# A change to a kernel

A Trainium2 kernel in Tile for eight cores. Each change is traced through the code before it is run; then its result is given, and at the end why.

## The inputs

From the reference program:

~~~python
D_MODEL = 4096
BATCH = 1
SEQ = 256
DEPTH = 1
HEAD_DIM = 128
N_HEADS = D_MODEL // HEAD_DIM
N_HEADS_A = N_HEADS // 2
N_HEADS_B = N_HEADS - N_HEADS_A
D_A = N_HEADS_A * HEAD_DIM
D_B = N_HEADS_B * HEAD_DIM
D_MIX = D_A + D_B
DILATED_PATTERNS = ((128, 1), (512, 4), (2048, 16))
Q_BLOCK = 128
NSA_KV_HEADS = 2
NSA_GROUP = N_HEADS_B // NSA_KV_HEADS
D_KV_B = NSA_KV_HEADS * HEAD_DIM
CMP_BLOCK = 32
CMP_STRIDE = 16
CMP_HIDDEN = 2 * HEAD_DIM
SLC_BLOCK = 64
SLC_TOP = 16
SLC_LOCAL = 2
WIN_B = 512
NORM_EPS = 1e-6
kernel_name = 'hybrid_dilated_nsa_block'
_drawn_inputs = setup_float32
def setup_float32(seed: int = 0) -> dict:
    key = jax.random.key(0)
    ks = jax.random.split(key, 14)
    d_in = sum(_in_widths())
    f = CMP_BLOCK * HEAD_DIM
    nrm = jax.random.normal
    return {
        'x': nrm(ks[0], (BATCH, SEQ, D_MODEL), jnp.float32),
        'norm_g': 1.0 + 0.02 * nrm(ks[1], (DEPTH, D_MODEL), jnp.float32),
        'w_in': nrm(ks[2], (DEPTH, D_MODEL, d_in), jnp.float32) * D_MODEL ** -0.5,
        'cmp_k_pe': 0.1 * nrm(ks[3], (DEPTH, CMP_BLOCK, HEAD_DIM), jnp.float32),
        'cmp_k_w1': nrm(ks[4], (DEPTH, f, CMP_HIDDEN), jnp.float32) * f ** -0.5,
        'cmp_k_w2': nrm(ks[5], (DEPTH, CMP_HIDDEN, HEAD_DIM), jnp.float32) * CMP_HIDDEN ** -0.5,
        'cmp_v_pe': 0.1 * nrm(ks[6], (DEPTH, CMP_BLOCK, HEAD_DIM), jnp.float32),
        'cmp_v_w1': nrm(ks[7], (DEPTH, f, CMP_HIDDEN), jnp.float32) * f ** -0.5,
        'cmp_v_w2': nrm(ks[8], (DEPTH, CMP_HIDDEN, HEAD_DIM), jnp.float32) * CMP_HIDDEN ** -0.5,
        'out_g_a': 1.0 + 0.02 * nrm(ks[9], (DEPTH, D_A), jnp.float32),
        'out_g_b': 1.0 + 0.02 * nrm(ks[10], (DEPTH, D_B), jnp.float32),
        'w_out': nrm(ks[11], (DEPTH, D_MIX, D_MODEL), jnp.float32) * D_MIX ** -0.5,
        'final_g': 1.0 + 0.02 * nrm(ks[12], (D_MODEL,), jnp.float32),
    }
def setup_float32(seed=0):
    import zlib
    import numpy as np
    out = dict(_drawn_inputs(seed))
    spreads = {}
    factors = {'norm_g': 3.205,
     'cmp_k_pe': 8.0,
     'out_g_a': 30.867,
     'out_g_b': 32.096,
     'final_g': 8.297,
     'cmp_v_pe': 5.465}
    for name, (base, spread) in spreads.items():
        noise = np.random.default_rng([zlib.crc32(name.encode()), seed]).standard_normal(out[name].shape)
        drawn = base * np.exp(spread * noise) if base else spread * noise
        out[name] = jnp.asarray(drawn.astype(out[name].dtype))
    for name, factor in factors.items():
        out[name] = (out[name] * factor).astype(out[name].dtype)
    return out
def setup_inputs():
    return {k: jnp.asarray(v).astype(jnp.bfloat16) for k, v in setup_float32(0).items()}
~~~

## The kernel

This version passes the check below.

~~~python
import math
import numpy as np
import concourse.bass as bass
from concourse import mybir
from concourse.libnrt import PhysicalAddress, get_dma_mask_from_physical, logical_to_physical_core_id
F32 = mybir.dt.float32
BF16 = mybir.dt.bfloat16
ALU = mybir.AluOpType
ACT = mybir.ActivationFunctionType
AX = mybir.AxisListType
ET = mybir.EngineType
NEG = -1.0e30
EPS = 1e-6
QA, KA, VA, ZA, QB, KV, ZB, GB = 0, 2048, 4096, 6144, 8192, 10240, 11776, 13824
CORES = ("core_a", "core_b", "hbm")
def input_shard_spec():
    return {
        "x": (None, None, CORES),
        "norm_g": (None, CORES),
        "cmp_k_pe": (None, CORES, None),
        "cmp_k_w1": (None, CORES, None),
        "cmp_v_pe": (None, CORES, None),
        "cmp_v_w1": (None, CORES, None),
        "out_g_a": (None, CORES),
        "out_g_b": (None, CORES),
        "w_out": (None, None, CORES),
        "final_g": (CORES,),
    }
def _slopes():
    sl = (2.0 ** (-8.0 * np.arange(1, 17) / 16)).astype(np.float32).reshape(8, 1, 2)
    return np.ascontiguousarray(np.broadcast_to(sl, (8, 128, 2)))
def kernel(tc, ins, outs):
    nc = tc.nc
    x, w_in, w_out, out = ins["x"], ins["w_in"], ins["w_out"], outs[0]
    sl_np = _slopes()
    sl_d = nc.inline_tensor(sl_np, name="slope_const")
    pe_, dve, act, pool, sp = nc.tensor, nc.vector, nc.scalar, nc.gpsimd, nc.sync
    groups = [list(range(8))]
    with (
        tc.sbuf_pool(name="sb", bufs=1) as sb,
        tc.sbuf_pool(name="wp", bufs=33) as wp,
        tc.sbuf_pool(name="tmp", bufs=3) as tp,
        tc.psum_pool(name="ps", bufs=8) as pp,
        tc.manual_schedule(),
    ):
        def bank(dt=F32):
            t = pp.tile([128, 512 if dt == F32 else 1024], dt, name="bank", tag="bank")
            return t
        xn = sb.tile([128, 2, 512], BF16, name="xn")
        ng = sb.tile([128, 4], BF16, name="ng")
        x_s = [sb.tile([128, 130 if p == 3 else 128], F32, name=f"x_s{p}") for p in range(4)]
        x_all = [sb.tile([128, 8, 130 if p == 3 else 128], F32, name=f"x_all{p}") for p in range(4)]
        idf = sb.tile([128, 128], F32, name="idf")
        idb = sb.tile([128, 128], BF16, name="idb")
        onesb = sb.tile([128, 128], BF16, name="onesb")
        rows = sb.tile([12, 128], BF16, name="rows")
        cols = sb.tile([128, 12], F32, name="cols")
        mA = sb.tile([128, 384], F32, name="mA")
        mC = sb.tile([128, 2, 15], F32, name="mC")
        cend = sb.tile([128, 2, 15], F32, name="cend")
        rvis = sb.tile([128, 2], F32, name="rvis")
        slp = sb.tile([128, 2], F32, name="slp")
        jrow = sb.tile([128, 384], F32, name="jrow")
        mB = sb.tile([128, 384], F32, name="mB")
        biasA = sb.tile([128, 2, 384], F32, name="biasA")
        biasB = sb.tile([128, 2, 384], F32, name="biasB")
        biasC = sb.tile([128, 2, 30], F32, name="biasC")
        warm = sb.tile([128, 512], BF16, name="warm")
        rr = sb.tile([128, 2], F32, name="rr")
        mhalf = sb.tile([128, 2], F32, name="mhalf")
        R = sb.tile([128, 256], F32, name="R")
        gates = sb.tile([128, 2, 6], F32, name="gates")
        w1 = sb.tile([128, 2, 4, 256], BF16, name="w1")
        w2 = sb.tile([128, 2, 2, 128], BF16, name="w2")
        gfin = sb.tile([128, 512], BF16, name="gfin")
        kv_s = sb.tile([128, 2, 192], BF16, name="kv_s")
        kv_all = sb.tile([128, 2, 1536], BF16, name="kv_all")
        kvg = sb.tile([128, 2, 4, 128], BF16, name="kvg")
        kwT = sb.tile([128, 2, 256], BF16, name="kwT")
        cT = sb.tile([128, 2, 2, 272], BF16, name="cT")
        rl = sb.tile([128, 2, 4, 30], BF16, name="rl")
        h_s = sb.tile([128, 120], F32, name="h_s")
        h_all = sb.tile([128, 8, 120], F32, name="h_all")
        kcmpT = sb.tile([128, 15], BF16, name="kcmpT")
        vcmp = sb.tile([128, 128], BF16, name="vcmp")
        qbT = sb.tile([128, 2, 256], BF16, name="qbT")
        qaT = sb.tile([128, 2, 256], BF16, name="qaT")
        kaT = sb.tile([128, 2, 256], BF16, name="kaT")
        va = sb.tile([128, 2, 256], BF16, name="va")
        I32 = mybir.dt.int32
        cntA, dist, dmod = biasA[:, 1, :], biasA[:, 0, :].bitcast(I32), biasB[:].bitcast(I32)
        oT = sb.tile([128, 4, 256], F32, name="oT")
        hitA = oT[:].rearrange("p a c -> p (a c)")[:, 0:384]
        y_s = [sb.tile([128, 130], F32, name=f"y_s{i}") for i in range(4)]
        y_all = [sb.tile([128, 8, 130], F32, name=f"y_all{i}") for i in range(4)]
        rab = sb.tile([128, 2, 2], F32, name="rab")
        tmpo = sb.tile([128, 2, 512], F32, name="tmpo")
        u_s = [sb.tile([128, 258], F32, name=f"u_s{i}") for i in range(2)]
        u_all = [sb.tile([128, 8, 258], F32, name=f"u_all{i}") for i in range(2)]
        shared = [t[:] for t in x_all] + [kv_all[:], h_all[:]] + [t[:] for t in y_all] + [t[:] for t in u_all]
        with tc.collective(replica_groups=groups, shared_outs=shared, sems=14) as cc:
            dve.memset(warm[:], 0.0)
            pool.memset(idf[:], 1.0)
            pool.affine_select(out=idf[:], in_=idf[:], pattern=[[-1, 128]], compare_op=ALU.is_equal,
                               fill=0.0, base=0, channel_multiplier=1)
            pool.tensor_copy(idb[:], idf[:])
            def after(inst, first, reason):
                tc.add_manual_dep(
                    inst.ins, first.ins.name,
                    mybir.DependencyInfo(mybir.DependencyClass.Sync, mybir.DependencyReason.DATA),
                    reason=reason)
            last = []
            DEPTH = 4
            def dma(out_ap, in_ap, paced=True):
                d = sp.dma_start(out=out_ap, in_=in_ap)
                if paced:
                    if len(last) >= DEPTH:
                        after(d, last[-DEPTH], "pace")
                    last.append(d)
                return d
            def kslice(t, i):
                return t.rearrange("(r q p) c -> q p r c", q=4, p=128)[i // 2, :, 4 * (i % 2):4 * (i % 2) + 4, :]
            def wtile():
                return wp.tile([128, 4, 262], BF16, name="wc", tag="wc")
            def wload(c0, i):
                t = wtile()
                dma(t[:, :, 0:256], kslice(w_in[0, :, bass.ds(c0, 256)], i))
                return t
            gcol = ins["norm_g"][0, :].rearrange("(k p) -> p k", p=128)
            act.dma_start(out=ng[:, 0:1], in_=gcol[:, 0:1])
            apid = act.partition_id()
            sp.dma_start(out=xn[:, :, 0:128], in_=x[0, :, 0:128].rearrange("(t p) c -> p t c", p=128))
            sp.dma_start(out=xn[:, :, 128:512], in_=x[0, :, 128:512].rearrange("(t p) c -> p t c", p=128))
            pid = sp.partition_id()
            vpid = dve.partition_id()
            others = {ET.SP: sp.snap((pid + 7) >> 3)}
            vhalf = nc.s_assert_within(vpid >> 2, 0, 1, skip_runtime_bounds_check_because="core index is below 8")
            p256 = sp.snap(pid * 256)
            p192 = sp.snap(pid * 192 + KV)
            wA = [[wtile()], [], [], []]
            last.append(act.dma_start(out=wA[0][0][:, :, 0:256],
                                      in_=kslice(w_in[0, :, bass.ds(act.snap(apid * 192 + KV), 256)], 0)))
            act.dma_start(out=rows[0:2, :], in_=ins["out_g_a"][0, :].rearrange("(k p) -> k p", p=128))
            act.dma_start(out=rows[2:4, :], in_=ins["out_g_b"][0, :].rearrange("(k p) -> k p", p=128))
            act.dma_start(out=rows[4:8, :], in_=ins["cmp_k_pe"][0, :, :])
            act.dma_start(out=rows[8:12, :], in_=ins["cmp_v_pe"][0, :, :])
            qb0 = wtile()
            qsrc = kslice(w_in[0, :, bass.ds(p256 + QB, 256)], 0)
            dma(qb0[:, 0:2, 0:256], qsrc[:, 0:2, :], False)
            sp.dma_start(out=ng[:, 1:4], in_=gcol[:, 1:4])
            wbank = bank()
            def warmup(n):
                for _ in range(n):
                    pe_.matmul(wbank[:], warm[:, 0:128], warm[:], start=True, stop=True)
            warmup(4)
            def xpiece(p):
                tx = bank(BF16)
                for tt in range(2):
                    pe_.transpose(tx[:, tt * 128:(tt + 1) * 128], xn[:, tt, p * 128:(p + 1) * 128], idb[:])
                return dve.tensor_tensor(out=x_s[p][:, 0:128].bitcast(BF16), in0=tx[:, 0:256],
                                         in1=ng[:, p:p + 1].to_broadcast([128, 256]), op=ALU.mult)
            ev0 = xpiece(0)
            warmup(1)
            for p in range(1, 4):
                xpiece(p)
            warmup(3)
            for tt in range(2):
                junk = tp.tile([128, 512], BF16, name="junk", tag="junk")
                act.activation(out=junk[:], in_=xn[:, tt, :], func=ACT.Square,
                               accum_out=x_s[3][:, 128 + tt:129 + tt])
            tpc = bank(BF16)
            def bcast(i, dst, src, pat, dep=None):
                inc = cc.remote_dma_broadcast_einops(dst, src, remote_sem=cc.sems[i], repeat=pat)
                if dep is not None:
                    after(cc.last_trigger, dep, "order on the DMA engines")
                cc.wait_inc(cc.sems[i], inc, acquire=[dst])
            for i in range(8):
                for a, c0 in enumerate((p192, p256 + QB, p256 + KA, p256 + QA)):
                    if i or a > 0:
                        if i == 0 and a == 1:
                            dma(qb0[:, 2:4, 0:256], qsrc[:, 2:4, :])
                            after(last[-1], ev0, "after the first piece")
                            wA[a].append(qb0)
                        else:
                            wA[a].append(wload(c0, i))
                        if i == 4 and a == 1:
                            dma(slp[:], sl_d[bass.ds(pid, 1), :, :].rearrange("o p c -> p (o c)"), False)
            def consts_0():
                pool.memset(onesb[:], 1.0)
                pool.memset(mhalf[:], -0.5)
                pool.iota(jrow[:, 0:128], pattern=[[1, 128]], base=0, channel_multiplier=0,
                          allow_small_or_imprecise_dtypes=True)
                pool.iota(jrow[:, 128:384], pattern=[[1, 256]], base=0, channel_multiplier=0,
                          allow_small_or_imprecise_dtypes=True)
                pool.memset(mB[:], 0.0)
                pool.affine_select(out=mB[:, 0:128], in_=mB[:, 0:128], pattern=[[-1, 128]],
                                   compare_op=ALU.is_ge, fill=NEG, base=0, channel_multiplier=1)
                pool.affine_select(out=mB[:, 128:384], in_=mB[:, 128:384], pattern=[[-1, 256]],
                                   compare_op=ALU.is_ge, fill=NEG, base=128, channel_multiplier=1)
                pool.iota(dist[:, 0:128], pattern=[[-1, 128]], base=1024, channel_multiplier=1)
                pool.iota(dist[:, 128:384], pattern=[[-1, 256]], base=1024 + 128, channel_multiplier=1)
                pool.iota(cend[:], pattern=[[0, 2], [16, 15]], base=31, channel_multiplier=0,
                          allow_small_or_imprecise_dtypes=True)
                pool.memset(mC[:], 0.0)
                pool.affine_select(out=mC[:], in_=mC[:], pattern=[[128, 2], [-16, 15]], compare_op=ALU.is_ge, fill=NEG,
                                   base=-31, channel_multiplier=1)
                pool.memset(rvis[:], 1.0)
                pool.affine_select(out=rvis[:], in_=rvis[:], pattern=[[128, 2]], compare_op=ALU.is_ge, fill=0.0,
                                   base=-31, channel_multiplier=1)
            def xcast(p):
                bcast(p, x_all[p][:], x_s[p][:], "R p c -> S p R c", last_x[(0, 3, 11, 18)[p]] if p else None)
            last_x = list(last)
            xcast(0)
            consts_0()
            seqs = {"va": [], "zb": [], "za": []}
            g0 = sp.snap(pid * 6 + GB)
            for i in range(8):
                seqs["va"].append(wload(p256 + VA, i))
                dma(seqs["va"][i][:, :, 256:262], kslice(w_in[0, :, bass.ds(g0, 6)], i), False)
            dma(w2[:, 0], ins["cmp_k_w2"][0].rearrange("(i p) c -> p i c", p=128))
            dma(w1[:, 0], ins["cmp_k_w1"][0].rearrange("(i p) c -> p i c", p=128))
            dma(w1[:, 1], ins["cmp_v_w1"][0].rearrange("(i p) c -> p i c", p=128))
            for nm, off in (("za", ZA), ("zb", ZB)):
                for i in range(8):
                    seqs[nm].append(wload(p256 + off, i))
                    if nm == "za" and i == 3:
                        dma(w2[:, 1], ins["cmp_v_w2"][0].rearrange("(i p) c -> p i c", p=128))
            wo = []
            korder = [(br, h, r) for br in range(2) for h in range(2) for r in range(8)]
            for n in range(16):
                br, h, r = korder[2 * n]
                t = wtile()
                src = w_out[0, br * 2048:(br + 1) * 2048, :].rearrange("(r h p) c -> h p r c", h=2, p=128)
                dma(t[:].rearrange("p a b -> p (a b)")[:, 0:1024].rearrange("p (a b) -> p a b", a=2),
                    src[h, :, r:r + 2, :])
                wo.append(t)
                if n == 3:
                    dma(gfin[:], ins["final_g"][:].partition_broadcast(128))
            def xk(kt, lo=0, n=256):
                return x_all[kt // 8][:, kt % 8, lo // 2:(lo + n) // 2].bitcast(BF16)
            kvp, qbp, kap, qap = ([bank(), bank()] for _ in range(4))
            def rms_scale(dst, src, n):
                dve.tensor_scalar(out=dst, in0=src, scalar1=1.0 / n, scalar2=EPS, op0=ALU.mult, op1=ALU.add)
                pool.tensor_tensor(out=dst, in0=dst, in1=mhalf[:, 0:dst.shape[1]], op=ALU.pow)
            diag = sb.tile([128, 2, 2, 128], BF16, name="diag")
            rhl = sb.tile([128, 2, 2], F32, name="rhl")
            rhb = sb.tile([128, 2], BF16, name="rhb")
            SC = 128.0 ** -0.5
            for i in range(8):
                for j in range(4):
                    for tt in range(2):
                        pe_.matmul(kvp[tt][:, 0:192], xk(4 * i + j, tt * 128, 128), wA[0][i][:, j, 0:192],
                                   start=(4 * i + j == 0), stop=(4 * i + j == 31))
                if i == 0:
                    pe_.transpose(tpc[:, 0:12], rows[:], idb[0:12, 0:12])
                    dve.tensor_copy(cols[:], tpc[:, 0:12])
                    dve.tensor_scalar(out=cols[:, 0:4], in0=cols[:, 0:4], scalar1=0.5, scalar2=None, op0=ALU.mult)
                if i == 1:
                    dve.tensor_scalar(out=cntA, in0=dist, scalar1=1024.0 + 128.0, scalar2=None, op0=ALU.is_le)
                    for n, m in enumerate((3, 15)):
                        dve.tensor_scalar(out=dmod[:, n, :], in0=dist, scalar1=m, scalar2=None, op0=ALU.bitwise_and)
                        dve.tensor_scalar(out=hitA, in0=dmod[:, n, :], scalar1=0.0, scalar2=None, op0=ALU.is_equal)
                        dve.tensor_tensor(out=cntA, in0=cntA, in1=hitA, op=ALU.add)
                    dve.tensor_scalar(out=mA[:], in0=cntA, scalar1=0.5, scalar2=NEG, op0=ALU.is_lt, op1=ALU.mult)
                    dve.tensor_tensor(out=mA[:], in0=mA[:], in1=mB[:], op=ALU.add)
                    for edge, step in ((1.5, math.log(2.0)), (2.5, math.log(1.5))):
                        dve.tensor_scalar(out=hitA, in0=cntA, scalar1=edge, scalar2=step, op0=ALU.is_gt, op1=ALU.mult)
                        dve.tensor_tensor(out=mA[:], in0=mA[:], in1=hitA, op=ALU.add)
                for a, dst in ((1, qbp), (2, kap), (3, qap)):
                    if i == 7 and a == 3:
                        rp = bank()
                        for tt in range(2):
                            for p in range(2):
                                pe_.matmul(rp[:, tt * 128:(tt + 1) * 128], onesb[:], diag[:, p, tt, :],
                                           start=(p == 0), stop=(p == 1))
                    for j in range(4):
                        for h in range(2):
                            pe_.matmul(dst[h][:, 0:256], wA[a][i][:, j, h * 128:(h + 1) * 128], xk(4 * i + j),
                                       start=(4 * i + j == 0), stop=(4 * i + j == 31))
                    if i == 0 and a == 2:
                        for p in range(1, 4):
                            xcast(p)
                            if p == 1:
                                for t in u_all:
                                    pool.memset(t[:], 0.0)
                    if i == 6 and a == 1:
                        dve.tensor_reduce(out=rr[:], in_=x_all[3][:, :, 128:130].rearrange("p r t -> p t r"),
                                          axis=AX.X, op=ALU.add)
                        rms_scale(rr[:], rr[:], 4096.0)
                        dve.tensor_copy(rhb[:], rr[:])
                        dve.tensor_copy(rhl[:, 0, :], rhb[:])
                        dve.tensor_tensor(out=rhl[:, 1, :], in0=rr[:], in1=rhl[:, 0, :], op=ALU.subtract)
                        for p in range(2):
                            for tt in range(2):
                                dve.tensor_scalar(out=diag[:, p, tt, :], in0=idb[:], scalar1=rhl[:, p, tt:tt + 1],
                                                  scalar2=None, op0=ALU.mult)
                        for h in range(2):
                            dve.scalar_tensor_tensor(out=biasB[:, h, :], in0=jrow[:], scalar=slp[:, h:h + 1], in1=mB[:],
                                                     op0=ALU.mult, op1=ALU.add)
                            dve.scalar_tensor_tensor(out=biasA[:, h, :], in0=jrow[:], scalar=slp[:, h:h + 1], in1=mA[:],
                                                     op0=ALU.mult, op1=ALU.add)
                            dve.scalar_tensor_tensor(out=biasC[:, h, :], in0=cend[:].rearrange("p t c -> p (t c)"), scalar=slp[:, h:h + 1],
                                                 in1=mC[:].rearrange("p t c -> p (t c)"), op0=ALU.mult, op1=ALU.add)
                    if i == 7 and a == 1:
                        for tt in range(2):
                            act.activation(out=kv_s[:, tt, :], in_=kvp[tt][:, 0:192], func=ACT.Copy,
                                           scale=rr[:, tt:tt + 1])
                        bcast(4, kv_all[:].rearrange("p a (r c) -> p a r c", r=8), kv_s[:], "R p a c -> S p a R c")
            dve.tensor_copy(R[:], rp[:, 0:256])
            for h in range(2):
                for dst, src, sc in ((qaT, qap, SC), (kaT, kap, 1.0)):
                    dve.scalar_tensor_tensor(out=dst[:, h, :], in0=src[h][:, 0:256], scalar=sc, in1=R[:],
                                             op0=ALU.mult, op1=ALU.mult)
            for h in range(2):
                dve.scalar_tensor_tensor(out=qbT[:, h, :], in0=qbp[h][:, 0:256], scalar=SC, in1=R[:],
                                         op0=ALU.mult, op1=ALU.mult)
            def wst(nm, h, half, box):
                if half == 0:
                    box[h] = bank()
                for kt in range(16 * half, 16 * half + 16):
                    pe_.matmul(box[h][:, 0:256], seqs[nm][kt // 4][:, kt % 4, h * 128:(h + 1) * 128],
                               xk(kt), start=(kt == 0), stop=(kt == 31))
            def nat_k(nm, j, box):
                for tt in range(2) if j == 0 else ():
                    box[tt] = bank()
                for kt in range(8 * j, 8 * j + 8):
                    for tt in range(2):
                        pe_.matmul(box[tt][:, 0:262], xk(kt, tt * 128, 128), seqs[nm][kt // 4][:, kt % 4, :],
                                   start=(kt == 0), stop=(kt == 31))
            def wst_k(nm, j, box):
                for h in range(2) if j == 0 else ():
                    box[h] = bank()
                for kt in range(8 * j, 8 * j + 8):
                    for h in range(2):
                        pe_.matmul(box[h][:, 0:256], seqs[nm][kt // 4][:, kt % 4, h * 128:(h + 1) * 128],
                                   xk(kt), start=(kt == 0), stop=(kt == 31))
            def s_stage(qT, kT):
                ps = bank()
                pe_.matmul(ps[:, 0:128], qT[:, 0:128], kT[:, 0:128], start=True, stop=True)
                pe_.matmul(ps[:, 128:384], qT[:, 128:256], kT, start=True, stop=True)
                return ps
            def m_stage(ps, bias):
                m = tp.tile([128, 8], F32, name="mm", tag="mm", bufs=7)
                e = tp.tile([128, 384], BF16, name="ee", tag="ee", bufs=6)
                for i, (lo, hi) in enumerate(((0, 128), (128, 384))):
                    t = tp.tile([128, 256], F32, name="sc", tag="sc", bufs=4)
                    dve.tensor_tensor_reduce(out=t[:, 0:hi - lo], in0=ps[:, lo:hi], in1=bias[:, lo:hi], scale=-1.0,
                                             scalar=3.0e38, op0=ALU.add, op1=ALU.min, accum_out=m[:, i:i + 1])
                    act.activation(out=e[:, lo:hi], in_=t[:, 0:hi - lo], func=ACT.Exp, bias=m[:, i:i + 1], scale=-1.0,
                                   accum_out=m[:, 2 + i:3 + i])
                return e, m
            def g_stage(em, gate):
                e, m = em
                p = tp.tile([128, 384], BF16, name="pt", tag="pt", bufs=6)
                dve.reciprocal(out=m[:, 4:6], in_=m[:, 2:4])
                for i, (lo, hi) in enumerate(((0, 128), (128, 384))):
                    if gate is None:
                        dve.tensor_scalar(out=p[:, lo:hi], in0=e[:, lo:hi], scalar1=m[:, 4 + i:5 + i], scalar2=None,
                                          op0=ALU.mult)
                    else:
                        dve.tensor_scalar(out=p[:, lo:hi], in0=e[:, lo:hi], scalar1=m[:, 4 + i:5 + i], scalar2=gate(i),
                                          op0=ALU.mult, op1=ALU.mult)
                return p
            def t_stage(p):
                t = bank(BF16)
                for i in range(3):
                    dst = (0, 1, 2)[i]
                    pe_.transpose(t[:, dst * 128:(dst + 1) * 128], p[:, i * 128:(i + 1) * 128], idb[:])
                pT = tp.tile([128, 384], BF16, name="pT", tag="pT", bufs=6)
                act.activation(out=pT[:], in_=t[:, 0:384], func=ACT.Copy)
                return pT
            def pv_stage(po, pT, v0, v1, first, lastp):
                pe_.matmul(po[:, 0:256], v0, pT[:, 0:256], start=first, stop=False, skip_group_check=True)
                pe_.matmul(po[:, 128:256], v1, pT[:, 256:384], start=False, stop=lastp, skip_group_check=True)
            vab, zab, zbb = {}, {}, {}
            gr = sb.tile([128, 2, 6], F32, name="gr")
            def evac_v(tt):
                act.activation(out=va[:, tt, :], in_=vab[tt][:, 0:256], func=ACT.Copy, scale=rr[:, tt:tt + 1])
                dve.tensor_scalar(out=gr[:, tt, :], in0=vab[tt][:, 256:262], scalar1=rr[:, tt:tt + 1],
                                  scalar2=None, op0=ALU.mult)
            def finish_o(idx, po):
                dve.tensor_copy(oT[:, idx, :], po[:, 0:256])
                sq = tp.tile([128, 256], BF16, name="sq", tag="sq", bufs=2)
                act.activation(out=sq[:], in_=po[:, 0:256], func=ACT.Square)
                return sq
            def ss_stage(idx, sq):
                s = bank()
                for tt in range(2):
                    pe_.matmul(s[:, tt:tt + 1], sq[:, tt * 128:(tt + 1) * 128], onesb[:, 0:1], start=True, stop=True)
                dve.tensor_copy(y_s[idx][:, 128:130], s[:, 0:2])
            def z_fin(idx, box, h):
                gcol = cols[:, idx:idx + 1]
                zs = tp.tile([128, 256], F32, name="zs", tag="zs", bufs=2)
                dve.tensor_tensor(out=zs[:], in0=box[h][:, 0:256], in1=R[:], op=ALU.mult)
                th = tp.tile([128, 256], F32, name="th", tag="th", bufs=2)
                act.activation(out=th[:], in_=zs[:], func=ACT.Tanh, scale=0.5)
                dve.scalar_tensor_tensor(out=th[:], in0=th[:], scalar=1.0, in1=zs[:], op0=ALU.add, op1=ALU.mult)
                dve.scalar_tensor_tensor(out=y_s[idx][:, 0:128].bitcast(BF16), in0=oT[:, idx, :], scalar=gcol, in1=th[:],
                                         op0=ALU.mult, op1=ALU.mult)
                bcast(6 + idx, y_all[idx][:], y_s[idx][:], "R p c -> S p R c")
            def pv_b(psT, pwT, pcT):
                po = bank()
                pv_stage(po, psT, kvg[:, 0, 1, :], kvg[:, 1, 1, :], True, False)
                pv_stage(po, pwT, kvg[:, 0, 3, :], kvg[:, 1, 3, :], False, False)
                pe_.matmul(po[:, 0:256], vcmp[0:15, :], pcT[0:15, :], start=False, stop=True, skip_group_check=True)
                return po
            def c_stage():
                ps = bank()
                for h in range(2):
                    for tt in range(2):
                        pe_.matmul(ps[:, (2 * h + tt) * 15:(2 * h + tt) * 15 + 15], qbT[:, h, tt * 128:(tt + 1) * 128],
                                   kcmpT[:], start=True, stop=True)
                t = sb.tile([128, 4, 15], F32, name="tc")
                mc = sb.tile([128, 3, 4], F32, name="mc")
                ec = sb.tile([128, 4, 15], F32, name="ec")
                pc = sb.tile([128, 4, 15], BF16, name="pc")
                dve.tensor_tensor(out=t[:].rearrange("p a c -> p (a c)"), in0=ps[:, 0:60],
                                  in1=biasC[:].rearrange("p h c -> p (h c)"), op=ALU.add)
                dve.tensor_reduce(out=mc[:, 0, :], in_=t[:], axis=AX.X, op=ALU.max)
                dve.tensor_tensor(out=t[:], in0=t[:], in1=mc[:, 0, :].unsqueeze(2).to_broadcast([128, 4, 15]),
                                  op=ALU.subtract)
                act.activation(out=ec[:], in_=t[:], func=ACT.Exp)
                dve.tensor_reduce(out=mc[:, 1, :], in_=ec[:], axis=AX.X, op=ALU.add)
                dve.reciprocal(out=mc[:, 2, :], in_=mc[:, 1, :])
                dve.tensor_tensor(out=mc[:, 2, :].rearrange("p (h t) -> p h t", h=2),
                                  in0=mc[:, 2, :].rearrange("p (h t) -> p h t", h=2),
                                  in1=gates[:].rearrange("p t (h b) -> p h t b", h=2)[:, :, :, 0], op=ALU.mult)
                dve.tensor_tensor(out=pc[:], in0=ec[:], in1=mc[:, 2, :].unsqueeze(2).to_broadcast([128, 4, 15]),
                                  op=ALU.mult)
                return pc
            def ct_stage(pc):
                t = bank(BF16)
                for i in range(4):
                    pe_.transpose(t[0:15, i * 128:(i + 1) * 128], pc[:, i, :], idb[:])
                pcT = sb.tile([128, 512], BF16, name="pcT")
                act.activation(out=pcT[0:15, :], in_=t[0:15, 0:512], func=ACT.Copy)
                return pcT
            gate = lambda h, b: (lambda tt: gates[:, tt, h * 3 + b:h * 3 + b + 1])
            nat_k("va", 0, vab)
            tk = bank(BF16)
            tkv = tk[:].rearrange("p (a t) -> p a t", a=4)
            for kvi in range(2):
                for g in range(2):
                    for tt in range(2):
                        c0 = kvi * 256 + g * 128
                        pe_.transpose(tkv[:, kvi * 2 + g, tt * 128:(tt + 1) * 128], kv_all[:, tt, c0:c0 + 128], idb[:])
            dve.tensor_copy(cT[:, 0, :, 0:256], tkv[:, 0:2, :])
            act.activation(out=cT[:, 1, :, 0:256], in_=tkv[:, 2:4, :], func=ACT.Copy)
            vgrp = dve.snap(vhalf * 128)
            kvv = kv_all[:].rearrange("p t (i c) -> p t i c", c=256)
            for tt in range(2):
                dve.tensor_copy(kvg[:, tt], kvv[:, tt, 2:6, bass.ds(vgrp, 128)])
            vl = dve.snap(vpid * 4)
            for kvi in range(2):
                dve.tensor_tensor(out=rl[:, kvi].rearrange("p i (g c) -> p g i c", g=2),
                                  in0=cT[:, kvi, :, bass.ds(vl, 240)].rearrange("p g (c s) -> p g s c", s=16)[:, :, 0:4, :],
                                  in1=cols[:, 4 + kvi * 4:8 + kvi * 4].unsqueeze(1).unsqueeze(3).to_broadcast([128, 2, 4, 15]),
                                  op=ALU.add)
            sa0 = s_stage(qaT[:, 0, :], kaT[:, 0, :])
            ea0 = m_stage(sa0, biasA[:, 0])
            nat_k("va", 1, vab)
            sa1 = s_stage(qaT[:, 1, :], kaT[:, 1, :])
            ea1 = m_stage(sa1, biasA[:, 1])
            pa0 = g_stage(ea0, None)
            tk2 = bank(BF16)
            for a, c in ((0, 0), (1, 2)):
                for tt in range(2):
                    pe_.transpose(tk2[:, a * 256 + tt * 128:a * 256 + (tt + 1) * 128], kvg[:, tt, c, :], idb[:])
            act.activation(out=kwT[:].rearrange("p a t -> p (a t)"), in_=tk2[:, 0:512], func=ACT.Copy)
            nat_k("va", 2, vab)
            ss0 = s_stage(qbT[:, 0, :], kwT[:, 0, :])
            es0 = m_stage(ss0, biasB[:, 0])
            pa1 = g_stage(ea1, None)
            pa0T = t_stage(pa0)
            nat_k("va", 3, vab)
            hp = bank()
            for kvi in range(2):
                for half in range(2):
                    o0 = (kvi * 2 + half) * 30
                    for i in range(4):
                        pe_.matmul(hp[:, o0:o0 + 30], w1[:, kvi, i, half * 128:(half + 1) * 128], rl[:, kvi, i, :],
                                   start=(i == 0), stop=(i == 3))
            dve.tensor_copy(h_s[:], hp[:, 0:120])
            bcast(5, h_all[:], h_s[:], "R p c -> S p R c")
            evac_v(0)
            evac_v(1)
            act.activation(out=gates[:], in_=gr[:], func=ACT.Tanh, scale=0.5)
            sw0 = s_stage(qbT[:, 0, :], kwT[:, 1, :])
            ew0 = m_stage(sw0, biasB[:, 0])
            dve.tensor_scalar(out=gates[:], in0=gates[:], scalar1=0.5, scalar2=0.5, op0=ALU.mult, op1=ALU.add)
            g0v = gates[:].rearrange("p t (h b) -> p t h b", h=2)[:, :, :, 0]
            dve.tensor_tensor(out=g0v, in0=g0v, in1=rvis[:].unsqueeze(2).to_broadcast([128, 2, 2]), op=ALU.mult)
            pa1T = t_stage(pa1)
            ps0 = g_stage(es0, gate(0, 1))
            wst_k("za", 0, zab)
            po = bank()
            pv_stage(po, pa0T, va[:, 0, 0:128], va[:, 1, 0:128], True, True)
            sqa0 = finish_o(0, po)
            ss1 = s_stage(qbT[:, 1, :], kwT[:, 0, :])
            es1 = m_stage(ss1, biasB[:, 1])
            pw0 = g_stage(ew0, gate(0, 2))
            ps0T = t_stage(ps0)
            wst_k("za", 1, zab)
            po = bank()
            pv_stage(po, pa1T, va[:, 0, 128:256], va[:, 1, 128:256], True, True)
            sqa1 = finish_o(1, po)
            hh = sb.tile([128, 4, 15], F32, name="hh")
            vg15 = dve.snap(vhalf * 15)
            dve.tensor_reduce(out=hh[:], in_=h_all[:].rearrange("p r (a c) -> p a c r", a=4)[:, :, bass.ds(vg15, 15), :],
                              axis=AX.X, op=ALU.add)
            h2 = sb.tile([128, 4, 15], F32, name="h2")
            hg = sb.tile([128, 4, 15], BF16, name="hg")
            dve.tensor_tensor(out=h2[:], in0=hh[:], in1=hh[:], op=ALU.mult)
            dve.tensor_scalar(out=h2[:], in0=h2[:], scalar1=0.044715, scalar2=1.0, op0=ALU.mult, op1=ALU.add)
            dve.tensor_tensor(out=h2[:], in0=h2[:], in1=hh[:], op=ALU.mult)
            act.activation(out=h2[:], in_=h2[:], func=ACT.Tanh, scale=0.7978845608028654)
            dve.scalar_tensor_tensor(out=hg[:], in0=h2[:], scalar=1.0, in1=hh[:], op0=ALU.add, op1=ALU.mult)
            sw1 = s_stage(qbT[:, 1, :], kwT[:, 1, :])
            ew1 = m_stage(sw1, biasB[:, 1])
            ps1 = g_stage(es1, gate(1, 1))
            ss_stage(0, sqa0)
            pw0T = t_stage(pw0)
            wst_k("za", 2, zab)
            pw1 = g_stage(ew1, gate(1, 2))
            cp = bank()
            for half in range(2):
                pe_.matmul(cp[:, 0:15], w2[:, 0, half, :], hg[:, half, :], start=(half == 0), stop=(half == 1))
            for half in range(2):
                pe_.matmul(cp[0:15, 128:256], hg[:, 2 + half, :], w2[:, 1, half, :], start=(half == 0), stop=(half == 1))
            dve.tensor_scalar(out=kcmpT[:], in0=cp[:, 0:15], scalar1=0.5, scalar2=None, op0=ALU.mult)
            dve.tensor_scalar(out=vcmp[0:15, :], in0=cp[0:15, 128:256], scalar1=0.5, scalar2=None, op0=ALU.mult)
            ss_stage(1, sqa1)
            wst_k("za", 3, zab)
            ps1T = t_stage(ps1)
            pc = c_stage()
            pw1T = t_stage(pw1)
            z_fin(0, zab, 0)
            z_fin(1, zab, 1)
            wst("zb", 0, 0, zbb)
            pcT = ct_stage(pc)
            wst("zb", 0, 1, zbb)
            sqb0 = finish_o(2, pv_b(ps0T, pw0T, pcT[:, 0:256]))
            sqb1 = finish_o(3, pv_b(ps1T, pw1T, pcT[:, 256:512]))
            wst("zb", 1, 0, zbb)
            ss_stage(2, sqb0)
            z_fin(2, zbb, 0)
            ss_stage(3, sqb1)
            wst("zb", 1, 1, zbb)
            z_fin(3, zbb, 1)
            def branch_scale(br):
                s4 = tp.tile([128, 2, 2], F32, name="s4", tag="s4", bufs=2)
                for h in range(2):
                    v = y_all[br * 2 + h][:, :, 128:130]
                    dve.tensor_reduce(out=s4[:, h, :], in_=v.rearrange("p r t -> p t r"), axis=AX.X, op=ALU.add)
                dve.tensor_tensor(out=rab[:, br, :], in0=s4[:, 0, :], in1=s4[:, 1, :], op=ALU.add)
                rms_scale(rab[:, br, :], rab[:, br, :], 2048.0)
            def oproj(br, outs_, hs=(0, 1)):
                for h in hs:
                    for r in range(8):
                        n = (br * 2 + h) * 8 + r
                        wt = wo[n // 2][:].rearrange("p a b -> p (a b)")[:, (n % 2) * 512:(n % 2) * 512 + 512]
                        for tt, dst, lo, hi in outs_:
                            pe_.matmul(dst[:, 0:hi - lo], y_all[br * 2 + h][:, r, tt * 64:(tt + 1) * 64].bitcast(BF16),
                                       wt[:, lo:hi], start=(h == 0 and r == 0), stop=(h == 1 and r == 7))
            cuts = ((0, 0, 256), (0, 256, 512), (1, 0, 320), (1, 320, 512))
            def span(i):
                tt, lo, hi = cuts[i]
                return tt, lo, hi, (slice(0, 1 + hi // 2) if lo == 0 else slice(1 + lo // 2, 258)), (0 if lo == 0 else 257)
            def to_rank0(items):
                for arm in tc.SwitchCoreId([ET.Pool]):
                    rank = arm.logical % 8
                    root = PhysicalAddress.from_phys(
                        logical_to_physical_core_id(arm.logical - rank, arm.node_id_4), node_id=arm.node_id_4)
                    for i in items:
                        tt, lo, hi, sl, c = span(i)
                        cc.remote_dma(u_all[tt][:, rank, sl], u_s[tt][:, sl], remote_sem=cc.sems[10 + i], pid=root.pnc,
                                      routing_id=root.rid,
                                      dma_engine_mask=get_dma_mask_from_physical(arm.pa.phys, root.phys))
                    if rank == 0:
                        for i in items:
                            tt, lo, hi, sl, c = span(i)
                            inc = 0
                            for k in range(8):
                                peer = logical_to_physical_core_id(arm.logical + k, arm.node_id_4)
                                inc += bin(get_dma_mask_from_physical(peer, root.phys)).count("1")
                            cc.wait_inc(cc.sems[10 + i], inc, acquire=[u_all[tt][:, :, sl]])
            us = {}
            def mix(i):
                tt, lo, hi, sl, c = span(i)
                n = hi - lo
                u = us[i] = tp.tile([128, 512], F32, name="u", tag="u", bufs=2)
                dve.scalar_tensor_tensor(out=u[:, 0:n], in0=accb[i][:, 0:n], scalar=rab[:, 1, tt:tt + 1],
                                         in1=tmpo[:, tt, lo:hi], op0=ALU.mult, op1=ALU.add)
            def square(i):
                tt, lo, hi, sl, c = span(i)
                n = hi - lo
                junk = tp.tile([128, 512], BF16, name="junk", tag="junk")
                act.activation(out=junk[:, 0:n], in_=us[i][:, 0:n], func=ACT.Square, accum_out=u_s[tt][:, c:c + 1])
            def gain(i):
                tt, lo, hi, sl, c = span(i)
                dve.tensor_tensor(out=u_s[tt][:, 1 + lo // 2:1 + hi // 2].bitcast(BF16), in0=us[i][:, 0:hi - lo],
                                  in1=gfin[:, lo:hi], op=ALU.mult)
            def tail1(i):
                mix(i)
                square(i)
                gain(i)
            epst = sb.tile([128, 1], F32, name="epst")
            rt = sb.tile([128, 2, 4], F32, name="rt")
            def ss_sum(dst, tt, c):
                dve.tensor_reduce(out=dst, in_=u_all[tt][:, :, c:c + 1].rearrange("p r t -> p t r"), axis=AX.X, op=ALU.add)
            def pre(tt):
                ss_sum(rt[:, tt, 0:1], tt, 0)
                dve.tensor_scalar(out=rt[:, tt, 0:1], in0=rt[:, tt, 0:1], scalar1=1.0 / 4096.0, scalar2=EPS,
                                  op0=ALU.mult, op1=ALU.add)
            def root(tt):
                ss_sum(rt[:, tt, 1:2], tt, 257)
                act.activation(out=rt[:, tt, 2:3], in_=rt[:, tt, 1:2], func=ACT.Sqrt, scale=1.0 / 4096.0,
                               bias=rt[:, tt, 0:1])
            def recip(tt):
                dve.reciprocal(out=rt[:, tt, 3:4], in_=rt[:, tt, 2:3])
            def put(tt, r0, n=2, on_act=False):
                v = u_all[tt][:, r0:r0 + n, 1:257].bitcast(BF16)
                if on_act:
                    act.activation(out=v, in_=v, func=ACT.Copy, scale=rt[:, tt, 3:4])
                else:
                    dve.tensor_scalar(out=v, in0=v, scalar1=rt[:, tt, 3:4], scalar2=None, op0=ALU.mult)
                stores.append((out[0, tt * 128:(tt + 1) * 128, :].rearrange("p (r c) -> p r c", r=8)[:, r0:r0 + n, :], v))
            stores = []
            acca = [bank(), bank()]
            accb = [bank() for _ in range(4)]
            def part(i, hs=(0, 1)):
                tt, lo, hi = cuts[i]
                oproj(1, ((tt, accb[i], lo, hi),), hs)
            def plus_x(tt):
                dve.scalar_tensor_tensor(out=tmpo[:, tt, :], in0=acca[tt][:], scalar=rab[:, 0, tt:tt + 1],
                                         in1=xn[:, tt, :], op0=ALU.mult, op1=ALU.add)
            oproj(0, ((0, acca[0], 0, 512), (1, acca[1], 0, 512)))
            branch_scale(0)
            plus_x(0)
            dve.memset(epst[:], EPS)
            act.activation(out=rt[:, 0, 0:1], in_=epst[:], func=ACT.Sqrt)
            branch_scale(1)
            plus_x(1)
            part(0, (0,))
            part(1, (0,))
            part(0, (1,))
            tail1(0)
            part(1, (1,))
            tail1(1)
            to_rank0((0, 1))
            pre(0)
            part(2)
            mix(2)
            root(0)
            square(2)
            gain(2)
            recip(0)
            put(0, 0, 1)
            put(0, 1, 1, on_act=True)
            part(3)
            tail1(3)
            to_rank0((2, 3))
            put(0, 2)
            put(0, 4, on_act=True)
            put(0, 6)
            pre(1)
            root(1)
            recip(1)
            put(1, 0, 1)
            put(1, 1, 2)
            put(1, 6, on_act=True)
            put(1, 3, 3)
            for arm in tc.Switch(others, 2):
                if arm == 0:
                    for dst, src in stores:
                        sp.dma_start(out=dst, in_=src)
~~~

## The check

Each version is built for the chip and then run in the instruction-level simulator with its race detector on. The run must end, and the outputs must be finite and agree with the reference within bounds. A version can fail by a data race, a semaphore race, a deadlock, NaN or inf, wrong values, a read of memory that it has not written, or a refusal by the build. The simulator fills memory that was never written with NaN and refuses most reads of bytes that still belong to an earlier tile. Tile gives a tile its slot at its first write; tiles of one tag take their slots in the order in which the code first writes them, while other ready work may be reordered; a deadlock over slots is found when the kernel is built. The race detector takes semaphore waits and drains, with what follows from them, as order. Queue order serves between TensorE's matmuls and transposes, except in the row-tile case below; on another engine it does not order a compute instruction's write after an earlier compute instruction's read, whatever the distance. It also counts as data races, when nothing orders them, two engines on one PSUM bank and 32-partition quadrant, reads included; two matmuls from different row tiles of one tiling mode into one bank and quadrant; and two Pool instructions in which different Q7 cores both read or both write the same 16 partitions, the cores being counted from each operand's start partition. A wait on an engine's compute instruction covers its earlier compute instructions. Most reads of SBUF or PSUM bytes last written under another tensor's name are refused, padding included.

## Change 1, to the kernel above

~~~diff
--- before.py
+++ after.py
@@ -126,10 +126,9 @@
                 t = wtile()
                 dma(t[:, :, 0:256], kslice(w_in[0, :, bass.ds(c0, 256)], i))
                 return t
-            gcol = ins["norm_g"][0, :].rearrange("(k p) -> p k", p=128)
-            act.dma_start(out=ng[:, 0:1], in_=gcol[:, 0:1])
             apid = act.partition_id()
             sp.dma_start(out=xn[:, :, 0:128], in_=x[0, :, 0:128].rearrange("(t p) c -> p t c", p=128))
+            sp.dma_start(out=ng[:], in_=ins["norm_g"][0, :].rearrange("(k p) -> p k", p=128))
             sp.dma_start(out=xn[:, :, 128:512], in_=x[0, :, 128:512].rearrange("(t p) c -> p t c", p=128))
             pid = sp.partition_id()
             vpid = dve.partition_id()
@@ -140,14 +139,13 @@
             wA = [[wtile()], [], [], []]
             last.append(act.dma_start(out=wA[0][0][:, :, 0:256],
                                       in_=kslice(w_in[0, :, bass.ds(act.snap(apid * 192 + KV), 256)], 0)))
+            qb0 = wtile()
+            act.dma_start(out=qb0[:, 0:2, 0:256],
+                          in_=kslice(w_in[0, :, bass.ds(act.snap(apid * 256 + QB), 256)], 0)[:, 0:2, :])
             act.dma_start(out=rows[0:2, :], in_=ins["out_g_a"][0, :].rearrange("(k p) -> k p", p=128))
             act.dma_start(out=rows[2:4, :], in_=ins["out_g_b"][0, :].rearrange("(k p) -> k p", p=128))
             act.dma_start(out=rows[4:8, :], in_=ins["cmp_k_pe"][0, :, :])
             act.dma_start(out=rows[8:12, :], in_=ins["cmp_v_pe"][0, :, :])
-            qb0 = wtile()
-            qsrc = kslice(w_in[0, :, bass.ds(p256 + QB, 256)], 0)
-            dma(qb0[:, 0:2, 0:256], qsrc[:, 0:2, :], False)
-            sp.dma_start(out=ng[:, 1:4], in_=gcol[:, 1:4])
             wbank = bank()
             def warmup(n):
                 for _ in range(n):
@@ -168,7 +166,6 @@
                 junk = tp.tile([128, 512], BF16, name="junk", tag="junk")
                 act.activation(out=junk[:], in_=xn[:, tt, :], func=ACT.Square,
                                accum_out=x_s[3][:, 128 + tt:129 + tt])
-            tpc = bank(BF16)
             def bcast(i, dst, src, pat, dep=None):
                 inc = cc.remote_dma_broadcast_einops(dst, src, remote_sem=cc.sems[i], repeat=pat)
                 if dep is not None:
@@ -178,7 +175,7 @@
                 for a, c0 in enumerate((p192, p256 + QB, p256 + KA, p256 + QA)):
                     if i or a > 0:
                         if i == 0 and a == 1:
-                            dma(qb0[:, 2:4, 0:256], qsrc[:, 2:4, :])
+                            dma(qb0[:, 2:4, 0:256], kslice(w_in[0, :, bass.ds(c0, 256)], 0)[:, 2:4, :])
                             after(last[-1], ev0, "after the first piece")
                             wA[a].append(qb0)
                         else:
@@ -251,10 +248,6 @@
                     for tt in range(2):
                         pe_.matmul(kvp[tt][:, 0:192], xk(4 * i + j, tt * 128, 128), wA[0][i][:, j, 0:192],
                                    start=(4 * i + j == 0), stop=(4 * i + j == 31))
-                if i == 0:
-                    pe_.transpose(tpc[:, 0:12], rows[:], idb[0:12, 0:12])
-                    dve.tensor_copy(cols[:], tpc[:, 0:12])
-                    dve.tensor_scalar(out=cols[:, 0:4], in0=cols[:, 0:4], scalar1=0.5, scalar2=None, op0=ALU.mult)
                 if i == 1:
                     dve.tensor_scalar(out=cntA, in0=dist, scalar1=1024.0 + 128.0, scalar2=None, op0=ALU.is_le)
                     for n, m in enumerate((3, 15)):
@@ -278,6 +271,10 @@
                             pe_.matmul(dst[h][:, 0:256], wA[a][i][:, j, h * 128:(h + 1) * 128], xk(4 * i + j),
                                        start=(4 * i + j == 0), stop=(4 * i + j == 31))
                     if i == 0 and a == 2:
+                        tpc = bank(BF16)
+                        pe_.transpose(tpc[:, 0:12], rows[:], idb[0:12, 0:12])
+                        dve.tensor_copy(cols[:], tpc[:, 0:12])
+                        dve.tensor_scalar(out=cols[:, 0:4], in0=cols[:, 0:4], scalar1=0.5, scalar2=None, op0=ALU.mult)
                         for p in range(1, 4):
                             xcast(p)
                             if p == 1:
~~~

### Trace

1. The diff, hunk by hunk.
   - Hunk 1: `gcol` and the ACT load of `ng[:, 0:1]` go. One SP load of all of `ng[:]` [128, 4] now sits between the two `xn` loads.
   - Hunk 2: `qb0 = wtile()` moves up. Its first half `[:, 0:2, 0:256]` is loaded by ACT, with `act.snap(apid * 256 + QB)`, between the `wA[0][0]` load and the `rows` loads. `qsrc`, the SP half load and the SP load of `ng[:, 1:4]` go. Tag `wc`.
   - Hunk 3: `tpc = bank(BF16)` goes from before `bcast`. Tag `bank`, 8 slots.
   - Hunk 4: the second half of `qb0` is loaded through `kslice(w_in[0, :, bass.ds(c0, 256)], 0)[:, 2:4, :]`.
   - Hunk 5: the transpose of `rows` and the two DVE writes of `cols` leave the place after the `kvp` matmuls of i = 0.
   - Hunk 6: the same four lines, with the `bank()` call, stand under `if i == 0 and a == 2`, before `xcast(1..3)`.

2. Hunk 1, shapes. `norm_g` is cut eight ways, so a core holds 512 values. `rearrange("(k p) -> p k", p=128)` gives k = 4 and [128, 4], which equals `ng` [128, 4] BF16. Element (p, k) is value 128k + p, as in the old two parts. The old SP load `ng[:, 1:4]` already had the last dim of step 128, so the access form is the same with count 4 in place of 3. The Trainium skill's DMA page says that such a last dim becomes one descriptor per element: 512 over k = 16 engines is 32 each plus one, far below its 65,535 limit. Legal.

3. Hunk 1, readers. Is any column of `ng` read before it is written? The only reader is `in1=ng[:, p:p + 1].to_broadcast([128, 256])` in `xpiece`, p = 0..3. The single load comes earlier in the code and covers columns 0..3; Tile makes each DVE read wait for it. Now p = 0 also waits for columns 1..3, which is only time. Is the deleted `gcol` used again? `z_fin` has `gcol = cols[:, idx:idx + 1]`, its own local. No other use.

4. Hunk 2, registers. `apid = act.partition_id()` still stands before the ACT loads, and `act.snap(...)` is an ACT value used by an ACT DMA. For core 0 the columns are 8192..8447, for core 7 they are 9984..10239. `w_in` is not in `input_shard_spec`, so it has its full width, beyond `GB` = 13824. The range is in bounds and the same as `p256 + QB` for SP.

5. Hunk 2, shape. `kslice(…, 0)` indexes r = 0 and q 0..3, giving [128, 4, 256]; `[:, 0:2, :]` is [128, 2, 256], equal to `qb0[:, 0:2, 0:256]`. Both sides have 128 as slowest dim. dtype is BF16 on both sides, so no cast is asked of an HWDGE queue.

6. Two queues now write one tile: ACT writes q 0..1, SP writes q 2..3. Do they overlap? A row of `qb0` is 4 × 262 elements: the ACT part touches elements 0..255 and 262..517, the SP part 524..779 and 786..1041. They are disjoint. The reader `wA[a][i][:, j, h * 128:(h + 1) * 128]` with a = 1, i = 0 depends on both, j = 0, 1 on the first and j = 2, 3 on the second. Columns 256..261 are never read, since h ends at 256. Closed by the tile dependencies.

7. Slot order of `wc`. First writes were `wA[0][0]`, `qb0`, then the loop's loads; they still are. Tiles total 32 + 24 + 16 = 72 in 33 slots, so the 34th waits for a release, in the same order as before. The new ACT load is the second tile and needs no release, so it cannot hold up the `rows` loads behind it.

8. Pacing. The old first-half load had `paced=False`, and the new one is not appended to `last` either. `last` therefore starts with the ACT `wA[0][0]` load, and `last_x[3]`, `last_x[11]`, `last_x[18]` name the same loads. The second half is still `dma(...)`, so `after(last[-1], ev0, ...)` is attached to it.

9. Can that wait close a circle? SP stops on `ev0`, a DVE multiply, which needs `tx` from PE, `xn[:, :, 0:128]` and `ng`. Both loads are issued on SP ahead of the waiting DMA. `idb` comes from Pool. No circle.

10. Hunk 4. At i = 0, a = 1 the tuple gives `c0 = p256 + QB`, an SP value on an SP DMA. The source is q 2..3 of block 0, what `qsrc[:, 2:4, :]` named. No line names `qsrc` afterwards.

11. Hunks 3, 5, 6, PSUM slots. First writes before: `wbank`, four `tx`, `kvp[0]`, `kvp[1]`, `tpc`, then `qbp`, `kap`, `qap`. Now: `wbank`, four `tx`, `kvp` ×2, `qbp` ×2, `kap` ×2, `tpc`, `qap` ×2. The first eight slots go to `wbank`, the `tx` four, `kvp` two and `qbp[0]`. `qbp[1]`, `kap` ×2, `tpc` and `qap[0]` then need the five early ones: `wbank` frees after `warmup(3)`, the `tx` after their DVE multiplies, all issued before i = 0. That makes five for five.

12. `qap[1]` is then the ninth live tile, with kvp, qbp, kap, `tpc` and `qap[0]` holding eight. Does it get a slot? It needs `tpc` released, which needs `dve.tensor_copy(cols[:], tpc[:, 0:12])`. That needs the transpose, which PE has ahead of `qap[1]`, and `rows`, from ACT DMAs that wait for nothing behind the transpose. DVE has only the `xpiece` multiplies before it. No deadlock. From i = 1 to 7 nothing else is taken until `rp`, when the `kvp` banks go after the ACT copies at i = 7, a = 1, as before.

13. Could the transpose wait on something after itself? PE at i = 0 uses `xk(0..3)`, that is `x_all[0]` alone, since 3 // 8 = 0. `xcast(0)` is ahead. `xcast(1..3)` follow the moved block and read only `x_s`, whose producers do not depend on `cols`. So peers do not wait on each other in a circle here.

14. PSUM contents. The transpose writes [128, 12] BF16 at columns 0..11, an even unit-step run starting on a word boundary, which the Trainium skill's PSUM page gives as landing in place. DVE reads just those 12 columns. The bits in the bank do not matter to `qap[1]`, whose first matmul has `start=(4 * i + j == 0)`; that clears them. `tpc` owns a whole bank, so DVE's read collides with no PE write until the release wait.

15. `cols` readers: `rl` uses columns 4..11 and `z_fin` columns 0..3, both far later in the code than i = 0. The 0.5 scale on columns 0..3 still follows the copy, Tile ordering them. DVE's next work, `cntA` at i = 1, touches neither. The name `tpc` is bound once, at i = 0, a = 2, and used only there.

16. Weighing: every moved read still follows its writer under the same name, the halves of `qb0` are disjoint, and no wait was removed whose partner stays. The riskiest new arrangement is `tpc` first written after `kap`, with `qap[1]` as ninth bank; `dve.tensor_copy(cols[:], tpc[:, 0:12])` closes it, as it frees the bank on work issued ahead of that request. The forecast is a pass.

Verdict before the run: it passes the check (chance of passing: 95 in 100).

### Result

The version passed the check.

## Why change 1 passed

A near version deadlocked:

~~~text
concourse.bass_interp.DeadlockException: Deadlock detected!
Tile bank_223 (needed by I-460, InstMatmult from kernel.py::253) is waiting for a slot of tag 'bank' (without tag= or offset=, a tile's tag is its name) of pool 'ps' (bufs=8); all of that tag's slots are held by bank_401, bank_402, bank_403, bank_404, bank_405, bank_406, bank_407, bank_408.
[cut]
~~~

From that version to this one:

~~~diff
--- before.py
+++ after.py
@@ -167,5 +167,4 @@
                 act.activation(out=junk[:], in_=xn[:, tt, :], func=ACT.Square,
                                accum_out=x_s[3][:, 128 + tt:129 + tt])
-            tpc = bank(BF16)
             def bcast(i, dst, src, pat, dep=None):
                 inc = cc.remote_dma_broadcast_einops(dst, src, remote_sem=cc.sems[i], repeat=pat)
@@ -251,8 +250,4 @@
                                    start=(4 * i + j == 0), stop=(4 * i + j == 31))
                 if i == 1:
-                    pe_.transpose(tpc[:, 0:12], rows[:], idb[0:12, 0:12])
-                    dve.tensor_copy(cols[:], tpc[:, 0:12])
-                    dve.tensor_scalar(out=cols[:, 0:4], in0=cols[:, 0:4], scalar1=0.5, scalar2=None, op0=ALU.mult)
-                if i == 1:
                     dve.tensor_scalar(out=cntA, in0=dist, scalar1=1024.0 + 128.0, scalar2=None, op0=ALU.is_le)
                     for n, m in enumerate((3, 15)):
@@ -277,4 +272,8 @@
                                        start=(4 * i + j == 0), stop=(4 * i + j == 31))
                     if i == 0 and a == 2:
+                        tpc = bank(BF16)
+                        pe_.transpose(tpc[:, 0:12], rows[:], idb[0:12, 0:12])
+                        dve.tensor_copy(cols[:], tpc[:, 0:12])
+                        dve.tensor_scalar(out=cols[:, 0:4], in0=cols[:, 0:4], scalar1=0.5, scalar2=None, op0=ALU.mult)
                         for p in range(1, 4):
                             xcast(p)
~~~

The easiest break was the supply of eight `bank` slots. The rule comes from the check text: Tile gives a slot at the tile's first write, not at the `bank()` call, and one tag's tiles are first written in code order.

At `if i == 0 and a == 2`, six accumulators are live: `kvp`, `qbp`, `kap`. The `tpc` transpose takes a seventh bank and `qap[0]` the eighth. `qap[1]` needs the bank `tpc` gives back. `dve.tensor_copy(cols[:], tpc[:, 0:12])` releases it, and needs only the transpose, already ahead on TensorE, and work issued earlier.

The near version put the transpose under `if i == 1`, after `qap` was first written. All eight accumulators were then open. The first to close, `kvp`, is read by the ACT copies at `i == 7 and a == 1`, after matmuls that stand behind the transpose.

The message fits: by the diff's hunk header, line 253 of the near version is the `tpc` transpose, so `bank_223`, which waits for a slot, is `tpc`. The consecutive `bank_401` to `bank_408` are likely the eight made by `for _ in range(4)`. Moving the `bank()` call alone would not cure this (not run).

The trace in hindsight. The forecast was right. Steps 11 and 12 decided it: five early banks serve `qbp[1]`, `kap` twice, `tpc` and `qap[0]`, and `qap[1]` is the ninth live tile, served by the release of `tpc`. The recount agrees.

Step 12 has a false clause: "DVE has only the `xpiece` multiplies before it". `dve.memset(warm[:], 0.0)` and the `vpid` read also stand earlier on VectorE. Neither waits for `tpc`, so the closing holds.

Step 5 also swaps two names: `kslice` indexes `q` with `i // 2` and slices `r`, so block 0 is q = 0 with r 0..3. The halves that steps 6 and 10 call q 0..1 and q 2..3 are r 0..1 and r 2..3. The shapes and the disjointness are unchanged.

The result settles, in the build and the simulator, the doubts over the bank order, the pacing wait on `ev0` and the two halves of `qb0`. It settles nothing about the chip.

To carry over. When a short-lived PSUM tile is moved among accumulators that fill every slot of its tag, count the live tiles at its first write, and check that its release depends only on work issued before the next tile that needs the slot.
